# A change to a kernel

A Trainium2 kernel in raw Bass. Each change is traced through the code before it is run; then its result is given, and at the end why.

## The inputs

From the reference program:

~~~python
D_MODEL = 1024
BATCH = 1
SEQ = 1024
DEPTH = 1
CHUNK = 64
POOL_WIDTH = D_MODEL // 2
POOL_WINDOWS = (2, 4, 8, 16)
N_POOL_GROUPS = len(POOL_WINDOWS)
POOL_GROUP = POOL_WIDTH // N_POOL_GROUPS
ATTN_WIDTH = D_MODEL - POOL_WIDTH
HEAD_DIM = 64
N_HEADS = ATTN_WIDTH // HEAD_DIM
Q_BLOCK = 128
IN_WIDTH = POOL_WIDTH + 3 * ATTN_WIDTH + N_HEADS
N_EXPERTS = 32
TOP_K = 4
D_EXPERT = D_MODEL
SWIGLU_LIMIT = 7.0
SWIGLU_ALPHA = 1.702
EXPERT_BLOCK = 128
RMS_EPS = 1e-5
kernel_name = 'hybrid_pool_fox_moe_block'
_drawn_inputs = setup_inputs
def setup_inputs(seed: int = 0) -> dict:
    key = jax.random.key(seed)
    ks = jax.random.split(key, 16)
    f32 = jnp.float32
    L = DEPTH
    def nrm(k, shape, scale):
        return jax.random.normal(k, shape, f32) * scale
    return {
        'x': nrm(ks[0], (BATCH, SEQ, D_MODEL), 1.0),
        'g_mix': 1.0 + nrm(ks[1], (L, D_MODEL), 0.05),
        'w_in': nrm(ks[2], (L, D_MODEL, IN_WIDTH), D_MODEL ** -0.5),
        'b_forget': 2.0 + nrm(ks[3], (L, N_HEADS), 0.5),
        'w_pool': nrm(ks[4], (L, N_POOL_GROUPS, POOL_GROUP, POOL_GROUP), POOL_GROUP ** -0.5),
        'pool_scale': 1.0 + nrm(ks[5], (L, POOL_WIDTH), 0.1),
        'w_out': nrm(ks[6], (L, D_MODEL, D_MODEL), D_MODEL ** -0.5),
        'g_ffn': 1.0 + nrm(ks[7], (L, D_MODEL), 0.05),
        'w_router': nrm(ks[8], (L, D_MODEL, N_EXPERTS), D_MODEL ** -0.5),
        'b_router': nrm(ks[9], (L, N_EXPERTS), 0.01),
        'w_up': nrm(ks[10], (L, N_EXPERTS, D_MODEL, 2 * D_EXPERT), D_MODEL ** -0.5),
        'b_up': nrm(ks[11], (L, N_EXPERTS, 2 * D_EXPERT), 0.01),
        'w_down': nrm(ks[12], (L, N_EXPERTS, D_EXPERT, D_MODEL), D_EXPERT ** -0.5),
        'b_down': nrm(ks[13], (L, N_EXPERTS, D_MODEL), 0.01),
        'g_final': 1.0 + nrm(ks[14], (D_MODEL,), 0.05),
    }
def setup_inputs(seed=0):
    import zlib
    import numpy as np
    out = dict(_drawn_inputs(seed))
    spreads = {}
    factors = {'b_up': 8.0, 'b_down': 8.0}
    for name, (base, spread) in spreads.items():
        noise = np.random.default_rng([zlib.crc32(name.encode()), seed]).standard_normal(out[name].shape)
        drawn = base * np.exp(spread * noise) if base else spread * noise
        out[name] = __import__('jax').numpy.asarray(drawn.astype(out[name].dtype))
    for name, factor in factors.items():
        out[name] = (out[name] * factor).astype(out[name].dtype)
    return out
~~~

## The kernel

This version passes the check below. Parts that the changes do not touch are left out, as marked.

~~~python
from contextlib import ExitStack, nullcontext
import numpy as np
import concourse.bass as bass
from concourse import mybir
F32 = mybir.dt.float32
F32R = mybir.dt.float32r
BF16 = mybir.dt.bfloat16
I32 = mybir.dt.int32
U32 = mybir.dt.uint32
ALU = mybir.AluOpType
ACT = mybir.ActivationFunctionType
AX = mybir.AxisListType
P = 128
D = 1024
S = 1024
KT = D // P
# ... lines 17 to 23 left out
NE = 32
TOPK = 4
EPS = 1e-5
LIMIT = 7.0
ALPHA = 1.702
NEG = -1.0e30
CW = 512
NCH = 6
SLOTS = 160
MAX_ITEMS = 57 + 4
ITEMS = 64
WIDTHS = (128, 136, 152, SLOTS)
# ... lines 36 to 42 left out
    def take(self, name, shape, dt, at=None):
        size = 1
        for n in shape[1:]:
            size *= n
        size *= 2 if dt == BF16 else 4
        off = self.at if at is None else at
        if at is None:
            self.at += (size + 31) // 32 * 32
            assert self.at <= self.end, (name, self.at, self.end)
        return self.nc.alloc_sbuf_tensor_at(name, shape, dt, offset=off)
def build(nc, x, g_mix, w_in, b_forget, w_pool, pool_scale, w_out, g_ffn, w_router, b_router,
          w_up, b_up, w_down, b_down, g_final, ident_in, out):
    ctx = ExitStack()
    with ctx:
        def sem(name):
            return ctx.enter_context(nc.semaphore(name))
# ... lines 59 to 68 left out
        raw = [keep.take(f"weights{i}", [P, KT, CW], F32) for i in range(NCH)]
        raw_r = [keep.take(f"weights{i}_r", [P, KT, CW], F32R, at=raw_at + 4 * KT * CW * i) for i in range(NCH)]
# ... lines 71 to 73 left out
        ident = keep.take("ident", [P, P], F32)
        identb = keep.take("identb", [P, P], BF16)
        one = keep.take("one", [P, 1], F32)
# ... lines 77 to 82 left out
        psum = [ps[:, i * 512:(i + 1) * 512] for i in range(8)]
        psum2 = [ps[:, i * 1024:(i + 1) * 1024] for i in range(4)]
        s_raw = [sem(f"chunk_landed{i}") for i in range(NCH)]
        s_pd = sem("item_chunk_used")
# ... lines 87 to 182 left out
        def quarter(t, q):
            return t[:, 2 * q:2 * q + 2, :]
# ... lines 185 to 196 left out
        with nc.Block() as block:
# ... lines 198 to 291 left out
            def evac(eng, n):
                eng.wait_ge(s_g, n + 1)
                if N_U <= n < N_Q:
                    g, half = divmod(n - N_U, 2)
                    if g >= 2:
                        eng.wait_ge(s_uv, POOL_DONE[g - 2])
                    dst = ubuf[g % 2][:, PAD + half * 512:PAD + half * 512 + 512]
                else:
                    if n >= 4:
                        eng.wait_ge(s_st[n % 4], stored_before(n))
                    dst = stage[n % 4][:]
                if n % 2 == 0:
                    eng.activation(dst, psum[n % 4][:], ACT.Copy).then_inc(s_ge[0], 1)
                else:
                    eng.tensor_copy(dst, psum[n % 4][:]).then_inc(s_ge[1], 1)
# ... lines 307 to 317 left out
            def _(act):
# ... lines 319 to 322 left out
                def squares(i):
# ... lines 324 to 328 left out
                    act.activation(rst[:, i:i + 1], ssq[:, i:i + 1], ACT.Sqrt, bias=epsb[:],
                                   scale=1.0 / D).then_inc(s_sq, 1)
# ... lines 331 to 359 left out
                def pool_out(g):
                    for half in range(2):
# ... lines 362 to 364 left out
                        act.activation(pout[g % 2][:, half * 512:half * 512 + 512], psum[6 + half][:], ACT.Copy,
                                       scale=psc[:, g:g + 1]).then_inc(s_pe, 1)
# ... lines 367 to 385 left out
            def _(dve):
# ... lines 387 to 417 left out
                for half in range(2):
                    dve.wait_ge(s_fa, half + 1)
                    dve.scalar_tensor_tensor(out=fz[:, half * 512:half * 512 + 512], in0=psum[6 + half][0:NH, :], scalar=bfc[:],
                                             in1=fln[:, half * 512:half * 512 + 512], op0=ALU.add, op1=ALU.add).then_inc(s_fv, 1)
                dve.wait_ge(s_fv, 2)
                dve.scalar_tensor_tensor(out=fabs[:], in0=fz[:], scalar=-1.0, in1=fz[:],
                                         op0=ALU.mult, op1=ALU.max).then_inc(s_fv, 1)
                def forget_cumulate():
                    dve.wait_ge(s_fa, 4)
                    dve.scalar_tensor_tensor(out=fabs[:], in0=fz[:], scalar=0.0, in1=fln[:],
                                             op0=ALU.min, op1=ALU.subtract).then_inc(s_fv, 1)
                    dve.wait_ge(s_fv, 4)
                    dve.tensor_scalar(fln[:], fabs[:], -1.0, None, ALU.mult).then_inc(s_fx, 1)
                    dve.wait_ge(s_fx, 1)
                    dve.tensor_tensor_scan(negc[:], fln[:], fln[:], 0.0, ALU.add, ALU.max).then_inc(s_fv, 1)
                dve.wait_ge(s_rc, PAD)
                cnt = 4
                for g in range(NG):
# ... lines 436 to 442 left out
                    for lev in range(g + 1):
# ... lines 444 to 448 left out
                        dve.tensor_tensor(dst[:, PAD:], src[:, PAD:], src[:, PAD - w:PAD + S - w],
                                          ALU.add).then_inc(s_uv, 1)
# ... lines 451 to 454 left out
                    dve.scalar_tensor_tensor(out=other[:, PAD:], in0=src[:, PAD:], scalar=1.0 / w,
                                             in1=u[:, PAD:], op0=ALU.mult, op1=ALU.subtract).then_inc(s_uv, 1)
                    cnt += 1
                    dve.wait_ge(s_uv, cnt)
                    dve.tensor_tensor(src[:, PAD:PAD + w - 1], src[:, PAD:PAD + w - 1], rc[:, 0:w - 1], ALU.mult).then_inc(s_uv, 1)
                    cnt += 1
                    dve.wait_ge(s_uv, cnt)
                    dve.tensor_tensor(other[:, PAD:PAD + w - 1], src[:, PAD:PAD + w - 1],
                                      u[:, PAD:PAD + w - 1], ALU.subtract).then_inc(s_uv, 1)
# ... lines 464 to 468 left out
                for n in range(N_Q, GRP):
# ... lines 470 to 475 left out
                    if n == N_Q + 8:
                        dve.wait_ge(s_nh, 1)
                        dve.tensor_tensor(ncl[:], negc[:], nch[:].bitcast(F32), ALU.subtract).then_inc(s_nl, 1)
# ... lines 479 to 635 left out
        with nc.Block() as block:
            @block.sync
            def _(sp):
# ... lines 639 to 641 left out
                sp.dma_start(gfr[:], g_ffn.to_broadcast([P, D])).then_inc(s_mc, 16)
                for half in range(2):
                    sp.dma_start(raw[4 + half][:], pro_chunks[4 + half]).then_inc(s_wo[half], 16)
# ... lines 645 to 654 left out
            def evac_pt(eng, j, n, parity):
                for tb, k0, blocks in banks(n):
# ... lines 657 to 662 left out
                    if parity == 0:
                        eng.activation(dst, src, ACT.Copy).then_inc(s_E[0], 1)
# ... lines 665 to 667 left out
            def _(act):
                act.sem_inc(s_P[0], P_AHEAD[0])
                act.sem_inc(s_P[1], P_AHEAD[1])
                act.sem_inc(s_E[0], 1)
# ... lines 672 to 677 left out
                def round_y(j, part):
                    act.wait_ge(s_yT[part], j + 1)
                    act.activation(four_tiles(ya_hi, j, part), psum[5 + part][:].rearrange("p (a b t) -> p a b t", a=2, b=2),
                                   ACT.Copy).then_inc(s_yh[part], 1)
                exp(0, 0)
                exp(0, 1)
                with act.Fori(0, NH // 2) as j:
                    for n in range(QT):
# ... lines 686 to 692 left out
                        if n == 5:
                            act.wait_ge(s_mc, 32)
                            act.activation(yp_hi[:, bass.ds(j, 1), :], ypool[:, bass.ds(j, 1), :], ACT.Copy).then_inc(s_oh, 1)
                        if n in (9, 13):
# ... lines 697 to 699 left out
                            act.activation(raw_r[half][:, q, :], raw[4 + half][:, q, :], ACT.Copy).then_inc(s_oh, 1)
                round_y(NH // 2 - 1, INNER)
            @block.vector
            def _(dve):
                dve.sem_inc(s_E[1], 1)
                dve.sem_inc(s_yl[OUTER], 1)
                dve.sem_inc(s_yl[INNER], 1)
                dve.sem_inc(s_Oy, 1)
# ... lines 708 to 715 left out
                def y_rows(j, n):
# ... lines 717 to 719 left out
                    dve.tensor_scalar(ytok[:, qi, h2 * HD:(h2 + 1) * HD], psum[7][:, 0:HD], rrs[:, n:n + 1], None,
                                      ALU.mult).then_inc(s_Oy, 1)
                def rest_y(j, part):
                    dve.wait_ge(s_yh[part], j + 1)
                    dve.tensor_tensor(four_tiles(ya_lo, j, part), psum[5 + part][:].rearrange("p (a b t) -> p a b t", a=2, b=2),
                                      four_tiles(ya_hi, j, part).bitcast(F32), ALU.subtract).then_inc(s_yl[part], 1)
                for n in (0, 1, 2):
                    neg_max(0, n)
                with dve.Fori(0, NH // 2) as j:
                    for n in range(QT):
# ... lines 730 to 743 left out
                        if n == 7:
                            dve.wait_ge(s_oh, 3 * j + 1)
                            dve.tensor_tensor(yp_lo[:, bass.ds(j, 1), :], ypool[:, bass.ds(j, 1), :],
                                              yp_hi[:, bass.ds(j, 1), :].bitcast(F32), ALU.subtract).then_inc(s_ol, 1)
                        if n in (11, 15):
# ... lines 749 to 751 left out
                            dve.tensor_tensor(raw_r[4 + half][:, q, :], raw[4 + half][:, q, :],
                                              raw_r[half][:, q, :].bitcast(F32), ALU.subtract).then_inc(s_ol, 1)
# ... lines 754 to 757 left out
            def _(pe):
                pe.sem_inc(s_T, 6)
                pe.sem_inc(s_O, 4)
# ... lines 761 to 839 left out
        s_dl = sem("disp_landed")
        BIGI = 4096
        DISP_CONSTS = 8 + NFULL + len(WIDTHS)
        xr = [m.take(f"x_res{i}", [P, D], F32) for i in range(2)]
        x2 = [m.take(f"x2_{i}", [P, D], F32) for i in range(4)]
        h2r = [m.take(f"h2_row{i}", [P, D], F32) for i in range(4)]
# ... lines 846 to 854 left out
        sqd = m.take("x2_square_dump", [P, D], BF16)
        rst2 = m.take("x2_rstd", [P, NT], F32)
        gsum = m.take("gate_sum", [P, NT, 2], F32)
        ohe = m.take("one_hot", [P, TOPK, NE], F32)
# ... lines 859 to 864 stand in the diff
        s_x2 = sem("x2_done")
        s_xs = sem("x2_squares")
# ... lines 867 to 877 left out
        s_b0 = sem("b_down_zeroed")
        s_bh = sem("b_down_rounded")
# ... lines 880 to 888 left out
        tbf = m.take("item_base", [P, ITEMS], F32)
        nit = m.take("class_last", [NE, NCLS + 2], I32)
# ... lines 891 to 896 stand in the diff
        gq = m.take("count_over", [NE, NFULL], F32)
        hx = m.take("class_below", [NE, NCLS + 1], F32)
# ... lines 899 to 905 left out
        part = m.take("last_part", [NE, ITEMS], F32)
# ... lines 907 to 913 left out
        xg = m.take("xg", [P, KT, SLOTS], F32)
        gl = m.take("glu", [P, 4, SLOTS], F32)
        sg = m.take("glu_sigmoid", [P, 4, SLOTS], F32)
        ln_ = m.take("lin", [P, 4, SLOTS], F32)
        tm = m.take("glu_lin", [P, 4, SLOTS], F32)
# ... lines 919 to 921 left out
        whi = [m.take(f"w_down_rounded{i}", [P, KT, CW], F32R) for i in range(2)]
        ac = [m.take(f"acc{i}", [P, D], F32, at=raw_at + 4 * D * i) for i in range(NT)]
        uh_at = m.at
        uh = m.take("hidden_r", [P, KT, P], F32R)
# ... lines 926 to 929 left out
        dump = m.take("final_dump", [P, D], BF16, at=rows_at)
        sel = m.take("select", [P, NT, 2 * P], BF16)
        pcol = m.take("position_col", [P, NT], F32)
        selx = m.take("expert_select", [P, P], F32R)
# ... lines 934 to 940 left out
        m.at = yp_at + 4 * 4 * S
        ul_at = m.at
# ... lines 943 to 948 stand in the diff
        s_pc = sem("position_col_done")
        s_sel = sem("select_done")
# ... lines 951 to 955 left out
        s_xe = [sem("xg_even_done"), sem("xg_odd_done")]
        s_gn = sem("gate_next_done")
        s_cur = sem("index_gate_now")
# ... lines 959 to 964 stand in the diff
        s_wb = sem("w_down_rest_done")
        s_rd = sem("rest_products")
        s_uh = sem("hidden_r_done")
        s_ul = sem("hidden_rest_done")
# ... lines 969 to 971 left out
        s_bs = sem("expert_select_done")
# ... lines 973 to 978 left out
        s_fo = sem("final_rows")
        s_fs = sem("final_stored")
# ... lines 981 to 986 stand in the diff
            def last_item(eng):
                return eng.value_load(nit[0:1, NCLS:NCLS + 1], min_val=NCLS - 1, max_val=MAX_ITEMS)
            def by_width(eng, ends, item):
                last_narrow = eng.value_load(nit[0:1, NCLS + 1:], min_val=1, max_val=MAX_ITEMS)
                first = 0
                for w, last, blocks in zip((P, *WIDTHS), (last_narrow, *ends), (1, 2, 2, 2, 2)):
                    with eng.Fori(first, last) as i:
                        item(i, w, blocks)
                    first = last
            def before_last(eng, i, w, n_items):
                return eng.If(i + 1 < n_items) if w == WIDTHS[-1] else nullcontext()
            def x_evac(eng, i, parity, blocks=2):
                for r in range(parity, 4, 2):
                    eng.wait_ge(s_xt, 4 * i + r + 1)
                    for b in range(blocks):
                        dst = xg[:, 2 * r:2 * r + 2, b * P:b * P + BLK[b]]
                        src = psum[4 + r][:, 2 * b * P:2 * (b + 1) * P].rearrange("p (k t) -> p k t", k=2)[:, :, 0:BLK[b]]
                        if parity == 0:
                            last = eng.activation(dst, src, ACT.Copy)
                        else:
                            last = eng.tensor_copy(dst, src)
                    last.then_inc(s_xe[parity], 1)
            @block.sync
            def _(sp):
                for i in range(NT):
# ... lines 1012 to 1014 left out
                    if i == 1:
                        sp.dma_start(wr[:], w_router[0].rearrange("(k p) e -> p k e", p=P)).then_inc(s_mc, 16)
                        sp.dma_start(brr[:], b_router.to_broadcast([P, NE])).then_inc(s_mc, 16)
# ... lines 1018 to 1023 stand in the diff
                e0 = sp.value_load(tab[0:1, 0:1], min_val=0, max_val=NE - 1)
                for c in range(NCH):
                    if c == 1:
                        n_items = sp.value_load(nit[0:1, NCLS - 1:NCLS], min_val=NE, max_val=MAX_ITEMS)
                    sp.dma_start(raw[c][:], item_chunk(e0, c)).then_inc(s_raw[c], 16)
                with sp.Fori(0, n_items - 1) as i:
                    e = sp.value_load(tab[0:1, bass.ds(i + 1, 1)], min_val=0, max_val=NE - 1)
                    for c in range(NCH):
                        sp.wait_ge(s_pd, i * NCH + (c + 1))
                        sp.dma_start(raw[c][:], item_chunk(e, c)).then_inc(s_raw[c], 16)
                sp.wait_ge(s_sd, n_items)
                sp.dma_start(gfin[:], g_final.unsqueeze(0).to_broadcast([P, D])).then_inc(s_gf, 16)
                last = last_item(sp)
                for i in range(NT):
                    if i % 4 == 0:
                        sp.wait_ge(s_pd, last * NCH + (1 + i // 4))
# ... lines 1040 to 1044 left out
            def _(pool):
                pool.iota(ioe[:], pattern=[[1, NE]], base=0, channel_multiplier=0,
# ... lines 1047 to 1053 stand in the diff
                pool.affine_select(out=tri[:], in_=onb[:], pattern=[[1, P]], compare_op=ALU.is_gt, fill=0.0,
                                   base=0, channel_multiplier=-1).then_inc(s_dc, 1)
# ... lines 1056 to 1063 left out
                for q, w in enumerate(WIDTHS[:-1]):
# ... lines 1065 to 1071 left out
                for i in range(NT):
# ... lines 1073 to 1079 left out
                    pool.dma_start(h2g_d[i * P:(i + 1) * P, 0:D], h2r[i % 4][:]).then_inc(s_hs[i % 4], 16)
# ... lines 1081 to 1093 left out
                pool.sem_inc(s_sd, 1)
# ... lines 1095 to 1102 left out
                with pool.Fori(0, n_items - 1) as i:
# ... lines 1104 to 1107 left out
                    for b in range(2):
                        pool.indirect_dma_start(out=acc_d, out_offset=bass.IndirectOffsetOnAxis(ap=ixc[0:BLK[b], b:b + 1], axis=0),
                                                in_=yr[b][0:BLK[b], :], in_offset=None, bounds_check=last_row,
                                                oob_is_err=False, compute_op=ALU.add).then_inc(s_sc, 16)
                    pool.wait_ge(s_sc, i * 32 + 32)
                    pool.sem_inc(s_sd, 1)
                pool.wait_ge(s_cur, n_items + 1)
                pool.wait_ge(s_pd, last * NCH + 3)
# ... lines 1116 to 1128 left out
            def _(act):
                def root(i):
# ... lines 1131 to 1135 left out
                    act.activation(tiny[:, 4:5], tiny[:, 3:4], ACT.Sqrt, bias=epsb[:], scale=1.0 / D).then_inc(s_xs, 1)
                def h2_t(i, b):
# ... lines 1138 to 1140 left out
                    act.activation(h2t[i % 2][:, 4 * b:4 * b + 4, :], psum[4 + b][:].rearrange("p (k t) -> p k t", k=4),
                                   ACT.Copy).then_inc(s_te, 1)
                def h2_rows(i):
                    act.wait_ge(s_xi, i + 1)
                    act.activation(h2r[i % 4][:], h2r[i % 4][:], ACT.Copy, scale=rst2[:, i:i + 1]).then_inc(s_h2, 1)
# ... lines 1146 to 1158 left out
                for i in range(NT):
                    last = act.activation(gall[:, i, :], ex[:, i, :], ACT.Copy, accum_out=gsum[:, i, 0:1])
                last.then_inc(s_ex, 1)
                act.wait_ge(s_gv, 2)
# ... lines 1163 to 1188 stand in the diff
                    act.wait_ge(s_rd, 2 * item + 2)
                    for j in range(4):
                        q = slice(32 * j, 32 * j + 32)
                        last = act.activation(yr[1][0:32, 256 * j:256 * j + 256], psum[1][q, 0:256], ACT.Copy, scale=gc[q, 1:2])
                    return last
                def y_evac(i, w):
# ... lines 1195 to 1198 left out
                    for c in (4, 5):
                        act.wait_ge(s_pd, i * NCH + (c + 1))
                        for q in range(2):
                            last = act.activation(yr[0][:, (c - 4) * 512 + q * 256:(c - 4) * 512 + q * 256 + 256],
                                                  psum[2 * (c % 2)][:, q * 256:q * 256 + 256], ACT.Copy, scale=gc[:, 0:1])
                            if q == 0:
# ... lines 1205 to 1211 stand in the diff
                def row_scale(source, j):
                    if j >= 1:
# ... lines 1214 to 1217 left out
                    act.activation(fs[:, NT + 2 + j:NT + 3 + j], fs[:, j:j + 1], ACT.Sqrt, bias=epsb[:],
                                   scale=1.0 / D).then_inc(s_fa2, 1)
# ... lines 1220 to 1233 left out
            def _(dve):
# ... lines 1235 to 1239 left out
                def residual(i, half):
# ... lines 1241 to 1245 left out
                    dve.tensor_tensor(x2[i % 4][:, c], psum[2 * (i % 2) + half][:], xr[i % 2][:, c], ALU.add).then_inc(s_x2, 1)
                def scaled(i, half):
# ... lines 1248 to 1251 left out
                    dve.tensor_tensor(h2r[i % 4][:, c], x2[i % 4][:, c], gfr[:, c], ALU.mult).then_inc(s_hg, 1)
# ... lines 1253 to 1255 left out
                def choose(i):
# ... lines 1257 to 1259 left out
                    dve.scalar_tensor_tensor(out=lg[:, i, :], in0=psum[6 + i % 2][:, 0:NE], scalar=rst2[:, i:i + 1], in1=brr[:],
                                             op0=ALU.mult, op1=ALU.add).then_inc(s_rv, 1)
# ... lines 1262 to 1271 left out
                    with nc.allow_low_precision(reason="a sum of four values that are 0 or 1, one at most 1"):
                        dve.tensor_reduce(msk[:, i, :], ohe[:].rearrange("p j e -> p e j"), AX.X, ALU.add).then_inc(s_rv, 1)
# ... lines 1274 to 1291 left out
                dve.tensor_tensor(ex[:], lg[:], top8[:, :, 0:1].to_broadcast([P, NT, NE]), ALU.subtract).then_inc(s_gl, 1)
# ... lines 1293 to 1306 left out
                dve.tensor_tensor(ex[:], ex[:], msk[:], ALU.mult).then_inc(s_gv, 1)
# ... lines 1308 to 1332 left out
                dve.tensor_scalar(nit[:, NCLS + 1:], cb[:, 0:1], -1.0, None, ALU.add)
# ... lines 1334 to 1338 left out
                done(dve.scalar_tensor_tensor(out=pm, in0=psum[0][:, 0:NT * NE], scalar=1.0, in1=mk,
                                              op0=ALU.add, op1=ALU.mult))
                dve.tensor_scalar(pm, pm, -1.0, None, ALU.add)
                dve.wait_ge(s_dp, 5)
                done(dve.tensor_copy(tab[:], psum[4][:, 0:ITEMS]))
                done(dve.tensor_scalar(tbf[:], psum[4][:, ITEMS:2 * ITEMS], NOBODY, None, ALU.add))
                dve.sem_inc(s_tb, 1)
                def bias_tables():
                    dve.wait_ge(s_dp, 4)
# ... lines 1348 to 1354 stand in the diff
                dve.sem_inc(s_hf, 1)
                dve.memset(gn[:], 0.0).then_inc(s_gn, 1)
                def position_col(i, blocks):
                    slots = P if blocks == 1 else SLOTS
                    e = dve.value_load(tab[0:1, bass.ds(i, 1)], min_val=0, max_val=NE - 1)
                    dve.wait_ge(s_ip, i + 1)
                    dve.tensor_scalar(pcol[:].unsqueeze(2), posm[:, :, bass.ds(e, 1)], tbf[:, bass.ds(i, 1)], None,
                                      ALU.subtract).then_inc(s_pc, 1)
# ... lines 1363 to 1366 left out
                def index(i, blocks):
                    token = psum[4][:, 0:2 * blocks].rearrange("p (b a) -> p b a", a=2)
                    dve.wait_ge(s_ip, i + 2)
                    dve.tensor_scalar(ixs[:, 0:blocks], token[:, :, 0], float(BIGI), None, ALU.add).then_inc(s_is, 1)
                    dve.wait_ge(s_is, i + 1)
                    dve.tensor_tensor(ixn[:, 0:blocks], ixs[:, 0:blocks], token[:, :, 1], ALU.add).then_inc(s_ix, 1)
                def x_in(i, blocks):
# ... lines 1374 to 1377 left out
                    dve.tensor_copy(gn[:, 0:1], rows[0][:, bass.ds(e + D, 1)]).then_inc(s_gn, 2 // blocks)
                    if blocks == 2:
                        for j in range(4):
                            last = dve.tensor_copy(gn[32 * j:32 * j + 32, 1:2], rows[1][0:32, bass.ds(e + D, 1)])
                        last.then_inc(s_gn, 1)
# ... lines 1383 to 1395 stand in the diff
                    if c in GLU:
                        dve.wait_ge(s_hf, 2 * i + part + 1)
                        for t in range(4):
                            last = dve.tensor_scalar(gl[:, t, 0:w], psum[2 * (c % 2) + t // 2][:, (t % 2) * w:(t % 2 + 1) * w],
                                                     bup[:, 4 * part + t, bass.ds(e, 1)], LIMIT, ALU.add, ALU.min)
                        last.then_inc(s_evd, 1)
                        return
                    for t in range(4):
                        last = dve.tensor_scalar(ln_[:, t, 0:w], psum[2 * (c % 2) + t // 2][:, (t % 2) * w:(t % 2 + 1) * w],
                                                 bup[:, KT + 4 * part + t, bass.ds(e, 1)], LIMIT + 1.0, ALU.add, ALU.min)
                    last.then_inc(s_evd, 1)
                    dve.wait_ge(s_evd, 4 * i + c + 1)
                    dve.scalar_tensor_tensor(out=tm[:, :, 0:w], in0=ln_[:, :, 0:w], scalar=1.0 - LIMIT, in1=gl[:, :, 0:w],
                                             op0=ALU.max, op1=ALU.mult).then_inc(s_tm, 1)
                    dve.wait_ge(s_tm, 2 * i + part + 1)
                    dve.wait_ge(s_sg, 2 * i + part + 1)
                    dve.tensor_tensor(hid[:, 4 * part:4 * part + 4, 0:w], tm[:, :, 0:w], sg[:, :, 0:w],
                                      ALU.mult).then_inc(s_hf, 1)
# ... lines 1414 to 1422 left out
                dve.tensor_copy(gn[:, 0:1], rows[0][:, bass.ds(e + D, 1)]).then_inc(s_gn, 1)
                x_evac(dve, 0, 1, 1)
                dve.wait_ge(s_rw[1], 16)
                dve.wait_ge(s_zy, 2)
                def item(i, w, blocks):
# ... lines 1428 to 1434 stand in the diff
                    dve.wait_ge(s_eva, 2 * i + 2)
                    dve.wait_ge(s_gn, 2 * i + 2)
# ... lines 1437 to 1462 stand in the diff
                    dve.wait_ge(s_fa2, 2 * j + 2)
                    dve.reciprocal(fs[:, 2 * NT + 4 + j:2 * NT + 5 + j], fs[:, NT + 2 + j:NT + 3 + j]).then_inc(s_fr, 1)
                    dve.wait_ge(s_fr, j + 1)
                    dve.scalar_tensor_tensor(out=dst, in0=src, scalar=fs[:, 2 * NT + 4 + j:2 * NT + 5 + j],
                                             in1=gfin[:], op0=ALU.mult, op1=ALU.mult).then_inc(s_fo, 1)
# ... lines 1468 to 1474 left out
                dve.tensor_tensor(yr[1][0:BLK[1], :], yr[1][0:BLK[1], :], arow[1][0:BLK[1], :], ALU.add).then_inc(s_fy, 1)
                for half in range(2):
                    dve.wait_ge(s_pd, last * NCH + (half + 5))
                    h = slice(half * 512, half * 512 + 512)
                    dve.scalar_tensor_tensor(out=yr[0][:, h], in0=psum[2 * half][:], scalar=gc[:, 0:1], in1=arow[0][:, h],
                                             op0=ALU.mult, op1=ALU.add).then_inc(s_fy, 1)
# ... lines 1481 to 1483 left out
            def _(pe):
                pe.wait_ge(s_mc, 32)
                def out_proj(i, half, between):
# ... lines 1487 to 1492 left out
                    for k in range(KT):
                        hi = yp_hi[:, k, tok] if k < 4 else ya_hi[:, k - 4, tok]
                        lo = yp_lo[:, k, tok] if k < 4 else ya_lo[:, k - 4, tok]
# ... lines 1496 to 1547 left out
                    last = pe.matmul(o, tri[:], msk[:, i, :], start=(i == 0), stop=True)
                last.then_inc(s_dp, 1)
# ... lines 1550 to 1556 stand in the diff
                pe.wait_ge(s_dv, N_ROW)
                pe.matmul(psum[4][:, 0:2 * ITEMS], onf[0:NE, :], row2[:].rearrange("e a i -> e (a i)"), start=True,
                          stop=True).then_inc(s_dp, 1)
                def index_product(i, blocks):
                    pe.wait_ge(s_sel, i + 1)
                    for b in range(blocks):
# ... lines 1563 to 1566 left out
                def x_rows_ready(i):
                    for b in range(2):
                        pe.wait_ge(s_rw[b], 16 * i + 16)
                    pe.wait_ge(s_ix, i + 1)
                def x_transpose(k, blocks=2):
                    for b in range(blocks):
                        c = (2 * b + k % 2) * P
                        last = pe.transpose(psum[4 + k // 2][:, c:c + P], rows[b][:, k * P:(k + 1) * P], ident[:])
                    if k % 2 == 1:
                        last.then_inc(s_xt, 1)
                def group(i, w, c):
                    if c == 0:
                        pe.wait_ge(s_eva, 2 * i + 1)
                        pe.wait_ge(s_xe[0], 2 * i + 2)
                        pe.wait_ge(s_xe[1], 2 * i + 2)
                    elif c == 1:
                        pe.wait_ge(s_eva, 2 * i + 2)
                    else:
                        pe.wait_ge(s_evd, 4 * i + c - 1)
                    pe.wait_ge(s_raw[c], 16 * i + 16)
                    for t in range(4):
                        o = psum[2 * (c % 2) + t // 2][:, (t % 2) * w:(t % 2 + 1) * w]
                        for k in range(KT):
# ... lines 1590 to 1595 stand in the diff
                        for j in range(4):
                            c, n = 4 + j // 2, 256 * (j % 2)
                            last = pe.matmul(psum[1][32 * j:32 * j + 32, 0:256], hid[:, k, P:], raw[c][:, k, n:n + 256],
                                             start=(k == 0), stop=False)
                    if part == 1:
                        for j in range(4):
# ... lines 1602 to 1636 stand in the diff
                pe.wait_ge(s_tb, 1)
                ends = class_ends(pe)
# ... lines 1639 to 1641 left out
                for k in range(KT):
                    x_transpose(k, 1)
                pe.wait_ge(s_bt, 1)
                def item(i, w, blocks):
                    group(i, w, 0)
                    group(i, w, 1)
# ... lines 1648 to 1653 stand in the diff
                        x_rows_ready(i + 1)
                    else:
                        with pe.If(i + 1 < n_items):
# ... lines 1657 to 1663 stand in the diff
def kernel(**inputs):
    import concourse.bacc as bacc
# ... lines 1666 to 1672 left out
    args.append(nc.dram_tensor("out_0", (1, S, D), F32, kind="ExternalOutput").ap())
# ... lines 1674 to 1676 left out
~~~

## The check

Each version is built for the chip and then run in the instruction-level simulator with its race detector on. The run must end, and the outputs must be finite and agree with the reference within bounds. A version can fail by a data race, a semaphore race, a deadlock, NaN or inf, wrong values, a read of memory that it has not written, or a refusal by the build. The simulator fills memory that was never written with NaN and refuses most reads of bytes that still belong to an earlier tile.

## Change 1, to the kernel above

~~~diff
--- before.py
+++ after.py
@@ -859,6 +859,7 @@
         gall = m.take("gates_dense", [P, NT, NE], F32)
         bdn = m2.take("b_down_sb", [P, D], F32)
         ioe = m.take("iota_e", [P, NE], F32)
+        bu2 = m.take("b_up_second_part", [P, D], F32)
         s_io = sem("iota_e_set")
         s_xr = [sem(f"x_res_landed{i}") for i in range(2)]
         s_og = sem("out_proj_done")
@@ -891,6 +892,7 @@
         bup = m.take("b_up_t", [P, 2 * KT, NE], F32)
         bdn_at = m.at
         bdn_r = m.take("b_down_split", [P, D], F32R)
+        bur = m.take("b_up_split", [P, D], F32R)
         pme = m.take("expert_rows", [P, NE], F32)
         moe_at = m.at
         sm = m.take("small", [NE, 8], F32)
@@ -943,6 +945,8 @@
         ul = m.take("hidden_rest", [P, KT, P], F32R)
         arow = [m.take(f"acc_rows{b}", [P, D], F32, at=raw_at + 4 * (KT * CW * 2 + D * b)) for b in range(2)]
         yr = [m.take(f"y_rows{b}", [P, D], F32) for b in range(2)]
+        xl = m.take("xg_rest", [P, KT, P], F32R)
+        xh = m.take("xg_rounded", [P, KT, P], F32R)
         BLK = (P, SLOTS - P)
         s_z = sem("rows_select_zeroed")
         s_zy = sem("y_zeroed")
@@ -959,6 +963,9 @@
         s_evd = sem("up_evacuated")
         s_eva = sem("down_evacuated")
         s_sg = sem("sigmoid_done")
+        s_xh = sem("xg_rounded_done")
+        s_xl = sem("xg_rest_done")
+        s_ht = sem("hidden_transposed")
         s_tm = sem("glu_lin_done")
         s_hf = sem("hidden_done")
         s_wa = sem("w_down_rounded")
@@ -981,6 +988,9 @@
         s_po = sem("last_rows_stored")
         s_gf = sem("g_final_landed")
         GLU = (0, 2)
+        def as_rows(t):
+            return t[:].rearrange("p a s -> p (a s)")[:, 0:CW]
+        gl_rows, sg_rows, ln_rows, tm_rows = as_rows(gl), as_rows(sg), as_rows(ln_), as_rows(tm)
         with nc.Block() as block:
             def class_ends(eng):
                 return [eng.value_load(nit[0:1, c:c + 1], min_val=c + 2, max_val=MAX_ITEMS) for c in range(NCLS)]
@@ -1018,6 +1028,8 @@
                         sp.dma_start(bul[:], b_up[0]).then_inc(s_dl, 16)
                         for r in range(2):
                             sp.dma_start(bdn[r * NE:(r + 1) * NE, :], b_down[0]).then_inc(s_dl, 16)
+                            sp.dma_start(bu2[r * NE:(r + 1) * NE, 0:CW], b_up[0, :, CW:D]).then_inc(s_dl, 16)
+                            sp.dma_start(bu2[r * NE:(r + 1) * NE, CW:], b_up[0, :, D + CW:]).then_inc(s_dl, 16)
                 sp.wait_ge(s_ex, 3)
                 sp.dma_start(h2g_d.rearrange("(i p) r -> p i r", p=P)[:, :, D:ROW], gall[:]).then_inc(s_gs, 16)
                 sp.wait_ge(s_tb, 1)
@@ -1047,7 +1059,8 @@
                           allow_small_or_imprecise_dtypes=True).then_inc(s_io, 1)
                 pool.wait_ge(s_io, 1)
                 pool.memset(bdn[2 * NE:, :], 0.0).then_inc(s_b0, 1)
-                pool.wait_ge(s_b0, 1)
+                pool.memset(bu2[2 * NE:, :], 0.0).then_inc(s_b0, 1)
+                pool.wait_ge(s_b0, 2)
                 pool.memset(onf[:], 1.0).then_inc(s_dc, 1)
                 pool.memset(onb[:], 1.0).then_inc(s_dc, 1)
                 pool.wait_ge(s_dc, 2)
@@ -1163,26 +1176,49 @@
                 for i in range(NT):
                     last = act.activation(gall[:, i, :], ex[:, i, :], ACT.Copy, scale=gsum[:, i, 1:2])
                 last.then_inc(s_ex, 1)
-                act.wait_ge(s_b0, 1)
-                act.wait_ge(s_dl, 48)
+                act.wait_ge(s_b0, 2)
+                act.wait_ge(s_dl, 112)
                 act.wait_ge(s_og, 2 * NT)
                 act.activation(bdn_r[:], bdn[:], ACT.Copy).then_inc(s_bh, 1)
+                act.activation(bur[:, 0:CW], bu2[:, 0:CW], ACT.Copy).then_inc(s_bh, 1)
+                act.activation(bur[:, CW:], bu2[:, CW:], ACT.Identity, bias=one[:]).then_inc(s_bh, 1)
                 act.sem_inc(s_eva, 2)
                 act.sem_inc(s_ye, 1)
                 act.wait_ge(s_tb, 1)
                 ends = class_ends(act)
                 n_items = ends[-1]
-                def round_weights(i, c):
+                def round_weights(i, c, quarters=range(4)):
                     act.wait_ge(s_raw[c], 16 * i + 16)
-                    for q in range(4):
-                        act.activation(quarter(whi[c - 4], q), quarter(raw[c], q), ACT.Copy).then_inc(s_wa, 1)
+                    for q in quarters:
+                        act.activation(quarter(whi[c % 2], q), quarter(raw[c], q), ACT.Copy).then_inc(s_wa, 1)
                 def round_hidden(i, part):
                     act.wait_ge(s_hf, 2 * i + part + 2)
                     act.activation(uh[:, 4 * part:4 * part + 4, :], hid[:, 4 * part:4 * part + 4, 0:P], ACT.Copy).then_inc(s_uh, 1)
-                def sigmoids(i, w):
-                    for part, c in enumerate(GLU):
-                        act.wait_ge(s_evd, 4 * i + c + 1)
-                        act.activation(sg[:, :, 0:w], gl[:, :, 0:w], ACT.Sigmoid, scale=ALPHA).then_inc(s_sg, 1)
+                def sigmoid(i, part, w):
+                    act.wait_ge(s_evd, 4 * i + GLU[part] + 1)
+                    act.activation(sg[:, :, 0:w], gl[:, :, 0:w], ACT.Sigmoid, scale=ALPHA).then_inc(s_sg, 1)
+                def narrow_item(i):
+                    act.wait_ge(s_xe[0], 2 * i + 2)
+                    act.wait_ge(s_xe[1], 2 * i + 2)
+                    act.activation(xh[:], xg[:, :, 0:P], ACT.Copy).then_inc(s_xh, 1)
+                    round_weights(i, 2)
+                    sigmoid(i, 0, P)
+                    round_weights(i, 3)
+                    round_hidden(i, 0)
+                    act.wait_ge(s_evd, 4 * i + 3)
+                    act.activation(sg_rows, gl_rows, ACT.Sigmoid, scale=ALPHA).then_inc(s_sg, 1)
+                    act.wait_ge(s_pd, NCH * i + 3)
+                    round_weights(i, 4)
+                    act.wait_ge(s_pd, NCH * i + 4)
+                    round_weights(i, 5, range(2))
+                    act.wait_ge(s_ht, i + 1)
+                    act.activation(uh[:, 4:, :], psum[1][:].rearrange("p (k t) -> p k t", k=4), ACT.Copy).then_inc(s_uh, 1)
+                    round_weights(i, 5, range(2, 4))
+                def wide_item(i, w):
+                    for part in range(2):
+                        sigmoid(i, part, w)
+                        if part == 0:
+                            act.sem_inc(s_wa, 8)
                         round_weights(i, 4 + part)
                         round_hidden(i, part)
                 def y_rest(item):
@@ -1205,7 +1241,10 @@
                                 last.then_inc(s_ye, 2)
                         last.then_inc(s_eva, 1)
                 def item(i, w, blocks):
-                    sigmoids(i, w)
+                    if w == P:
+                        narrow_item(i)
+                    else:
+                        wide_item(i, w)
                     with before_last(act, i, w, n_items):
                         x_evac(act, i + 1, 0, blocks)
                         y_evac(i, w)
@@ -1348,7 +1387,10 @@
                     dve.tensor_copy(bup[:, 0:KT, :], psum[2][:, 0:KT * NE].rearrange("p (t e) -> p t e", t=KT))
                     dve.tensor_scalar(bup[:, KT:, :], psum[2][:, KT * NE:].rearrange("p (t e) -> p t e", t=KT), 1.0, None, ALU.add)
                     dve.tensor_tensor(pme[:], ident[:, 0:NE], ident[:, NE:2 * NE], ALU.add)
-                    dve.wait_ge(s_bh, 1)
+                    dve.wait_ge(s_bh, 3)
+                    dve.tensor_tensor(bur[NE:2 * NE, 0:CW], bu2[NE:2 * NE, 0:CW], bur[NE:2 * NE, 0:CW].bitcast(F32), ALU.subtract)
+                    dve.scalar_tensor_tensor(out=bur[NE:2 * NE, CW:], in0=bu2[NE:2 * NE, CW:], scalar=1.0,
+                                             in1=bur[NE:2 * NE, CW:].bitcast(F32), op0=ALU.add, op1=ALU.subtract)
                     done(dve.tensor_tensor(bdn_r[NE:2 * NE, :], bdn[NE:2 * NE, :], bdn_r[NE:2 * NE, :].bitcast(F32), ALU.subtract))
                     dve.sem_inc(s_bt, 1)
                 dve.sem_inc(s_cur, 1)
@@ -1383,13 +1425,31 @@
                     x_evac(dve, i, 1, blocks)
                 def weight_rest(i, c, quarters):
                     for q in quarters:
-                        dve.wait_ge(s_wa, 8 * i + 4 * (c - 4) + q + 1)
-                        dve.tensor_tensor(quarter(raw_r[c], q), quarter(raw[c], q), quarter(whi[c - 4], q).bitcast(F32),
+                        dve.wait_ge(s_wa, 16 * i + 4 * (c - 2) + q + 1)
+                        dve.tensor_tensor(quarter(raw_r[c], q), quarter(raw[c], q), quarter(whi[c % 2], q).bitcast(F32),
                                           ALU.subtract).then_inc(s_wb, 1)
                 def hidden_rest(i, part):
                     dve.wait_ge(s_uh, 2 * i + part + 1)
                     h = slice(4 * part, 4 * part + 4)
                     dve.tensor_tensor(ul[:, h, :], hid[:, h, 0:P], uh[:, h, :].bitcast(F32), ALU.subtract).then_inc(s_ul, 1)
+                def second_part_rows(i):
+                    dve.wait_ge(s_pd, i * NCH + 3)
+                    dve.wait_ge(s_hf, 2 * i + 2)
+                    dve.tensor_scalar(gl_rows, psum[0][:], LIMIT, None, ALU.min).then_inc(s_evd, 1)
+                    weight_rest(i, 4, range(4))
+                    dve.wait_ge(s_pd, i * NCH + 4)
+                    dve.tensor_scalar(ln_rows, psum[2][:], LIMIT + 1.0, None, ALU.min).then_inc(s_evd, 1)
+                    dve.wait_ge(s_evd, 4 * i + 4)
+                    dve.scalar_tensor_tensor(out=tm_rows, in0=ln_rows, scalar=1.0 - LIMIT, in1=gl_rows,
+                                             op0=ALU.max, op1=ALU.mult).then_inc(s_tm, 1)
+                    dve.wait_ge(s_tm, 2 * i + 2)
+                    dve.wait_ge(s_sg, 2 * i + 2)
+                    dve.tensor_tensor(ln_rows, tm_rows, sg_rows, ALU.mult).then_inc(s_hf, 1)
+                    weight_rest(i, 5, range(2))
+                    dve.wait_ge(s_uh, 2 * i + 2)
+                    dve.tensor_tensor(ul[:, 4:, :], psum[1][:].rearrange("p (k t) -> p k t", k=4), uh[:, 4:, :].bitcast(F32),
+                                      ALU.subtract).then_inc(s_ul, 1)
+                    weight_rest(i, 5, range(2, 4))
                 def evac(i, w, c, e):
                     dve.wait_ge(s_pd, i * NCH + (c + 1))
                     part = c // 2
@@ -1428,7 +1488,13 @@
                     e = dve.value_load(tab[0:1, bass.ds(i, 1)], min_val=0, max_val=NE - 1)
                     with before_last(dve, i, w, n_items):
                         position_col(i + 1, blocks)
+                    if w == P:
+                        dve.wait_ge(s_xh, i + 1)
+                        dve.tensor_tensor(xl[:], xg[:, :, 0:P], xh[:].bitcast(F32), ALU.subtract).then_inc(s_xl, 1)
+                        weight_rest(i, 2, range(3))
                     evac(i, w, 0, e)
+                    if w > P:
+                        dve.sem_inc(s_wb, 8)
                     dve.tensor_copy(selx[:], pme[:, bass.ds(e, 1)].to_broadcast([P, P])).then_inc(s_bs, 1)
                     dve.wait_ge(s_sd, i + 1)
                     dve.wait_ge(s_ye, 4 * i + 1)
@@ -1437,26 +1503,24 @@
                     dve.wait_ge(s_ix, i + 1)
                     dve.tensor_copy(ixc[:], ixn[:])
                     dve.tensor_copy(gc[:], gn[:]).then_inc(s_cur, 1)
+                    if w == P:
+                        weight_rest(i, 2, range(3, 4))
+                        weight_rest(i, 3, range(4))
                     with before_last(dve, i, w, n_items):
                         index(i + 1, blocks)
-                    for c in range(1, 4):
-                        evac(i, w, c, e)
-                        if c == 1:
-                            if w == P:
-                                weight_rest(i, 4, range(4))
-                            hidden_rest(i, 0)
-                        elif c == 2:
-                            if w == P:
-                                weight_rest(i, 5, range(4))
-                        elif w == P:
-                            hidden_rest(i, 1)
-                        else:
-                            for part in range(2):
-                                dve.wait_ge(s_rd, 2 * i + part + 1)
-                                for down in (4, 5):
-                                    weight_rest(i, down, range(2 * part, 2 * part + 2))
-                                if part == 0:
-                                    hidden_rest(i, 1)
+                    evac(i, w, 1, e)
+                    hidden_rest(i, 0)
+                    if w == P:
+                        second_part_rows(i)
+                    else:
+                        evac(i, w, 2, e)
+                        evac(i, w, 3, e)
+                        for part in range(2):
+                            dve.wait_ge(s_rd, 2 * i + part + 1)
+                            for down in (4, 5):
+                                weight_rest(i, down, range(2 * part, 2 * part + 2))
+                            if part == 0:
+                                hidden_rest(i, 1)
                     with before_last(dve, i, w, n_items):
                         x_in(i + 1, blocks)
                 def scaled_rows(dst, src, j):
@@ -1550,7 +1614,7 @@
                 pe.wait_ge(s_dv, N_CLS)
                 pe.matmul(psum[3][0:NE, 0:NCLS], trif[0:NE, 0:NE], cc[:], start=True, stop=True)
                 pe.matmul(psum[3][0:NE, NCLS:2 * NCLS], onf[0:NE, 0:NE], cc[:], start=True, stop=True).then_inc(s_dp, 1)
-                pe.wait_ge(s_dl, 48)
+                pe.wait_ge(s_dl, 112)
                 for t in range(2 * KT):
                     last = pe.transpose(psum[2][:, t * NE:(t + 1) * NE], bul[:, t * P:(t + 1) * P], ident[0:NE, 0:NE])
                 last.then_inc(s_dp, 1)
@@ -1590,6 +1654,43 @@
                             last = pe.matmul(o, raw[c][:, k, t * P:(t + 1) * P], xg[:, k, 0:w],
                                              start=(k == 0), stop=(k == KT - 1))
                     last.then_inc(s_pd, 1)
+                def row_group(i, c):
+                    o, lo = psum[2 * (c % 2)][:], raw_r[c]
+                    pe.wait_ge(s_evd, 4 * i + c - 1)
+                    if c == 2:
+                        pe.wait_ge(s_xl, i + 1)
+                        pe.wait_ge(s_bs, i + 1)
+                    for k in range(KT):
+                        if k % 2 == 0:
+                            pe.wait_ge(s_wb, 16 * i + 4 * (c - 2) + k // 2 + 1)
+                        pe.matmul(o, xh[:, k, :], whi[c % 2][:, k, :], start=(k == 0), stop=False)
+                        pe.matmul(o, xh[:, k, :], lo[:, k, :], start=False, stop=False)
+                        pe.matmul(o, xl[:, k, :], whi[c % 2][:, k, :], start=False, stop=False)
+                    pe.matmul(o, selx[:], bur[:, (c - 2) * CW:(c - 1) * CW], start=False, stop=True).then_inc(s_pd, 1)
+                def narrow_down(i, blocks):
+                    for part in range(2):
+                        for c in (4, 5):
+                            o, lo = psum[2 * (c % 2)][:], raw_r[c]
+                            if part == 0:
+                                pe.wait_ge(s_evd, 4 * i + c - 1)
+                            if c == 4:
+                                pe.wait_ge(s_ul, 2 * i + part + 1)
+                            for k in range(4 * part, 4 * part + 4):
+                                if part == 0:
+                                    x_transpose(k + 4 * (c - 4), blocks)
+                                if k % 2 == 0:
+                                    pe.wait_ge(s_wb, 16 * i + 4 * (c - 2) + k // 2 + 1)
+                                pe.matmul(o, uh[:, k, :], whi[c % 2][:, k, :], start=(k == 0), stop=False)
+                                pe.matmul(o, uh[:, k, :], lo[:, k, :], start=False, stop=False)
+                                pe.matmul(o, ul[:, k, :], whi[c % 2][:, k, :], start=False, stop=False)
+                            if part == 0 and c == 4:
+                                pe.wait_ge(s_hf, 2 * i + 3)
+                                for j in range(4):
+                                    last = pe.transpose(psum[1][:, j * P:(j + 1) * P], ln_rows[:, j * P:(j + 1) * P], ident[:])
+                                last.then_inc(s_ht, 1)
+                            if part == 1:
+                                pe.matmul(o, selx[:], bdn_r[:, (c - 4) * CW:(c - 3) * CW], start=False, stop=True).then_inc(s_pd, 1)
+                    pe.sem_inc(s_rd, 2)
                 def rest_product(i, part):
                     pe.wait_ge(s_hf, 2 * i + part + 2)
                     for k in range(4 * part, 4 * part + 4):
@@ -1602,35 +1703,32 @@
                             last = pe.matmul(psum[1][32 * j:32 * j + 32, 0:256], selx[:, 0:32].bitcast(F32),
                                              bdn_r[:, 256 * j:256 * j + 256].bitcast(F32), start=False, stop=True)
                     last.then_inc(s_rd, 1)
-                def split_down(i, w, blocks, x_next):
+                def wide_down(i, blocks, x_next):
                     for c in (4, 5):
                         pe.wait_ge(s_raw[c], 16 * i + 16)
                     pe.wait_ge(s_bs, i + 1)
                     for part in range(2):
-                        if w > P:
-                            if part == 0:
-                                pe.wait_ge(s_evd, 4 * i + 3)
-                            rest_product(i, part)
+                        if part == 0:
+                            pe.wait_ge(s_evd, 4 * i + 3)
+                        rest_product(i, part)
                         pe.wait_ge(s_ul, 2 * i + part + 1)
                         for c in (4, 5):
                             if part == 0:
                                 pe.wait_ge(s_evd, 4 * i + c - 1)
                             for k in range(4 * part, 4 * part + 4):
                                 if k % 2 == 0:
-                                    pe.wait_ge(s_wa, 8 * i + 4 * (c - 4) + k // 2 + 1)
+                                    pe.wait_ge(s_wa, 16 * i + 4 * (c - 2) + k // 2 + 1)
                                 if part == 0 and x_next:
                                     x_transpose(k + 4 * (c - 4), blocks)
-                                pe.matmul(psum[2 * (c % 2)][:], uh[:, k, :], whi[c - 4][:, k, :], start=(k == 0), stop=False)
-                                pe.matmul(psum[2 * (c % 2)][:], ul[:, k, :], whi[c - 4][:, k, :], start=False, stop=False)
-                    for c, part in ((4, 0), (5, 0), (4, 1), (5, 1)) if w > P else ((4, 0), (4, 1), (5, 0), (5, 1)):
+                                pe.matmul(psum[2 * (c % 2)][:], uh[:, k, :], whi[c % 2][:, k, :], start=(k == 0), stop=False)
+                                pe.matmul(psum[2 * (c % 2)][:], ul[:, k, :], whi[c % 2][:, k, :], start=False, stop=False)
+                    for c, part in ((4, 0), (5, 0), (4, 1), (5, 1)):
                         o = psum[2 * (c % 2)][:]
-                        pe.wait_ge(s_wb, 8 * i + (4 * part + 2 * (c - 3) if w > P else 4 * (c - 3)))
+                        pe.wait_ge(s_wb, 16 * i + 8 + 4 * part + 2 * (c - 3))
                         for k in range(4 * part, 4 * part + 4):
                             pe.matmul(o, uh[:, k, :], raw_r[c][:, k, :], start=False, stop=False)
                         if part == 1:
                             pe.matmul(o, selx[:], bdn_r[:, (c - 4) * CW:(c - 3) * CW], start=False, stop=True).then_inc(s_pd, 1)
-                    if w == P:
-                        pe.sem_inc(s_rd, 2)
                 pe.sem_inc(s_ip, 1)
                 pe.wait_ge(s_z, 3)
                 index_product(0, 1)
@@ -1648,6 +1746,12 @@
                     with before_last(pe, i, w, n_items):
                         pe.wait_ge(s_ye, 4 * i + 1)
                         index_product(i + 1, blocks)
+                    if w == P:
+                        row_group(i, 2)
+                        row_group(i, 3)
+                        x_rows_ready(i + 1)
+                        narrow_down(i, blocks)
+                        return
                     group(i, w, 2)
                     group(i, w, 3)
                     if w < WIDTHS[-1]:
@@ -1657,7 +1761,7 @@
                             x_rows_ready(i + 1)
                             for k in range(KT):
                                 x_transpose(k)
-                    split_down(i, w, blocks, w < WIDTHS[-1])
+                    wide_down(i, blocks, w < WIDTHS[-1])
                 by_width(pe, ends, item)
 _INS = ["x", "g_mix", "w_in", "b_forget", "w_pool", "pool_scale", "w_out", "g_ffn", "w_router", "b_router",
         "w_up", "b_up", "w_down", "b_down", "g_final"]
~~~

### Trace

1. Hunks in order.
   - `bu2` [P,D] F32, 4096 B, from `m`.
   - `bur` [P,D] F32R, 4096 B.
   - `xl` and `xh` [P,KT,P] F32R, 4096 B each, after `yr`.
   - Semaphores `s_xh`, `s_xl`, `s_ht`.
   - `gl_rows`, `sg_rows`, `ln_rows`, `tm_rows`: flat 512-column views of the four [P,4,160] tiles.
   - SP: four more loads on `s_dl`.
   - Pool: `bu2` memset, `s_b0` to 2.
   - ACT: thresholds 2 and 112, two roundings into `bur`, `round_weights` on `whi[c % 2]`, `narrow_item`, `wide_item`.
   - DVE: `bur` rest rows, 16 counts of `s_wa`/`s_wb` per item, `second_part_rows`, new item order.
   - PE: `s_dl` 112, `row_group`, `narrow_down`, `wide_down`.

2. Who writes `bu2`? Pool writes rows 64..127. The DMAs write rows 0..31 and 32..63, columns 0..511 and 512..1023. Increments on `s_dl` are 16 + 2*16 + 4*16 = 112, which equals both waits. `s_b0` reaches 2. ACT therefore reads only written bytes, and the old 48 survives at neither printed wait.

3. Is the bias right? Chunk 2 is the second gate half, and `bur[:, 0:CW]` comes from `b_up[0, :, CW:D]`. Chunk 3 is the second linear half, with `one` added by `ACT.Identity`. Rows 64..127 of the second half become 1, but `pme` is `ident[:,0:NE]+ident[:,NE:2*NE]`, zero in those rows, so `selx` removes them. Rows 32..63 hold (bu2+1) minus the rounded value. DVE waits for `s_bh` 3, and both tensor inputs start at partition 32. The operands are legal.

4. `s_wa` by hand. A narrow item gives 4 chunks of 4, so 16. A wide item gives `sem_inc` 8 plus 8. For i=0, chunk 2 waits 1..4, chunk 3 5..8, chunk 4 9..12, chunk 5 13..16. The wide wait `16*i + 4*(c - 2) + q + 1` begins at 16i+9. Could the jump by 8 overtake old increments? ACT has already passed `y_evac(i-1)` with `s_pd` at 6i, which PE reaches only after consuming every old `whi`. Closed.

5. `s_wb`. The narrow DVE order is c2 q0-2, c2 q3, c3, c4, c5 q0-1, c5 q2-3, matching `16*i + 4*(c - 2) + k // 2 + 1`. A wide item gives 8 plus 8. PE waits for +10, +12, +14, +16, against c4 q0-1, c5 q0-1, c4 q2-3, c5 q2-3. These are equal. The wide `sem_inc(s_wb, 8)` follows `evac(i, w, 0, e)`, whose `s_pd` wait puts the previous item behind it.

6. Can `whi` be overwritten too early? `whi[0]` holds chunk 2, and chunk 4 is rounded after `s_pd` 6i+3. `whi[1]` changes after 6i+4. For the next item, `y_evac` waits for 6i+5 and 6i+6. DVE's reads lie before PE's through `s_wb`. As for `raw[2]`, SP reloads it after 6i+3, when the rest and the products are over.

7. `xh`/`xl`. ACT waits for both `s_xe` at 2i+2, so all eight k blocks of `xg` are in. DVE waits for `s_xh` i+1 and PE for `s_xl` i+1. Narrow items come first in `by_width`, so the counts equal i+1 at item 0, in the middle, and at the last narrow one. Can the next `x_evac` overwrite `xg` under these reads? Its transposes are issued after `row_group`, which waited for `s_xl`. The Trainium skill's TensorE page says matmuls start and complete in program order, so `s_xt` covers the `group` reads too. Closed.

8. The row tiles. `evac` part 0 leaves `s_evd` at 4i+2 and `s_hf` at 2i+2.
   - `gl_rows` is written after `wait_ge(s_hf, 2 * i + 2)`, later than the `tm` and sigmoid reads of `gl`.
   - ACT writes `sg_rows` after `s_evd` 4i+3, itself after DVE's last read of `sg`.
   - `ln_rows` is written over an `ln_` whose reader gave `s_tm` 2i+1, already waited for. It is written again only after `s_tm` 2i+2.
   - PE transposes it after `s_hf` 2i+3. The next `evac` 1 follows `s_pd` 6(i+1)+2.
   - Values: min LIMIT for the gate, min LIMIT+1 and max 1-LIMIT for the linear half that already holds +1.

   The flat view is used by every reader of this part, so the 160-column pitch does no harm.

9. PSUM bank 1. Group 0 leaves t=2,3 there; `evac` 0 clears it at `s_evd` 4i+1. The transposes then fill it. ACT reads at `s_ht` i+1, and DVE reads after `s_uh` 2i+2, so the two readers do not overlap. PE waits for `s_ul` 2i+2 in part 1, before `group(i+1, ..., 0)` writes it again. Bank 0 is reused after 4i+3 and bank 2 after 4i+4. Banks 4..7 take transposes only after `x_rows_ready` has seen `s_ix` i+2, when `index` has read bank 4. The sums in banks 0 and 2 stay open across parts, but nothing else starts a group there.

10. Is there a cycle? For i=0, ACT makes `xh` and rounds c2, needing only `s_xe` and `s_raw`. DVE does q0-2, then `evac` 0 at `s_pd` 1, which PE's group 0 gives. ACT does sigmoid 0 and rounds c3, and DVE does q3 and c3. PE reaches `index_product` before `index(1)` needs it. `evac` 1 leads to hidden part 0. PE finishes c2 at `s_pd` 3; DVE makes `gl_rows`; ACT does the sigmoid and rounds c4; PE reaches `s_pd` 4. DVE finishes c4, `ln_rows` and the product, `s_hf` 3, with no need of `s_ht`. PE runs c4 part 0 and transposes, `s_ht` 1. ACT had already rounded c5 q0-1, so DVE and PE proceed. ACT then gives `s_uh` 2 and rounds q2-3, and part 1 follows. The order is the same for a middle trip. Of Pool's gather waits, lines 1104-1107 are left out.

11. Wide path. `wide_item` keeps the sigmoid, weight, hidden order, and `wide_down` keeps `s_raw`, `s_bs`, `rest_product`. `s_rd` gets 2 per item from either path. With w=P and blocks=2 the next item exists, since only the 160 class can be last.

12. Space grows by 16 KiB per partition. Takes, jumps and ends of `m` are partly left out, so the total cannot be formed. `xl`, `xh` lie behind `ul` and `yr`, past yp_at + 16 KiB, which may cover projection operands. ACT waited for `s_og` 2*NT before writing `bur` and `xh`, and DVE's `xl` follows `s_xh`. `bu2` is written early, at an offset whose surroundings are not printed.

13. Nothing traced fails. The riskiest new access is PE's transpose of `ln_rows` into bank 1 inside `narrow_down`. It is closed by `pe.wait_ge(s_hf, 2 * i + 3)` and, for the reuse, by `s_ul` 2i+2. The doubt left is the unseen space bound. The forecast is a pass.

Verdict before the run: it passes the check (chance of passing: 80 in 100).

### Result

The version passed the check.

## Why change 1 passed

A near version failed with a semaphore race:

~~~text
SemaphoreRace: DVE (I-5633) increments semaphore 237:w_down_rest_done from 496 to 504 and is not ordered after PE (I-7924)'s wait for it >= 494, which can be met by DVE (I-5524) (incremented it to 493), DVE (I-5528) (incremented it to 494) and also by this update: on hardware the wait may pass after either.
~~~

From that version to this one:

~~~diff
--- before.py
+++ after.py
@@ -1216,7 +1216,8 @@
                     round_weights(i, 5, range(2, 4))
                 def wide_item(i, w):
-                    act.sem_inc(s_wa, 8)
                     for part in range(2):
                         sigmoid(i, part, w)
+                        if part == 0:
+                            act.sem_inc(s_wa, 8)
                         round_weights(i, 4 + part)
                         round_hidden(i, part)
@@ -1492,7 +1493,7 @@
                         dve.tensor_tensor(xl[:], xg[:, :, 0:P], xh[:].bitcast(F32), ALU.subtract).then_inc(s_xl, 1)
                         weight_rest(i, 2, range(3))
-                    else:
+                    evac(i, w, 0, e)
+                    if w > P:
                         dve.sem_inc(s_wb, 8)
-                    evac(i, w, 0, e)
                     dve.tensor_copy(selx[:], pme[:, bass.ds(e, 1)].to_broadcast([P, P])).then_inc(s_bs, 1)
                     dve.wait_ge(s_sd, i + 1)
~~~

The easiest place to break was the bulk step on `s_wb` in a wide item. The near version ran `dve.sem_inc(s_wb, 8)` before `evac(i, w, 0, e)`.

The message has DVE going from 496 to 504. 496 is 16*31, so this is item 31. PE's open wait is for at least 494, or 16*30+14. In `wide_down`, `16 * i + 8 + 4 * part + 2 * (c - 3)` gives 494 for item 30, `c` 4, part 1. In `narrow_down` it is chunk 5, second quarter. The wide wait is likely the one. It stands after item 30's transposes, so DVE's `x_evac` does not cover it. The narrow one stands before the last transpose, which `x_evac` does wait for.

The passing version runs `evac` first. Its `dve.wait_ge(s_pd, i * NCH + (c + 1))` is 187 for item 31. PE raises `s_pd` to 187 only in `group(31, ..., 0)`, after all of item 30's waits on `s_wb`, so the step of 8 can meet none of them.

The rule comes from the message: an increment must be ordered after an earlier wait that it could also meet, or after the increments that this wait counted. The order comes from the code.

On a chip. No chip run of this version is shown, and a pass in the simulator leaves that open.

The trace in hindsight. The forecast was right. Step 5 decided it: it names `evac(i, w, 0, e)` and its `s_pd` wait as what puts the previous item behind the step of 8. The near version's message confirms that this order matters. Step 4 asked the same of `s_wa` and closed it by `y_evac`.

The recount agrees on 112 for `s_dl`, 16 per item on both semaphores, +10, +12, +14, +16 in the wide path, and 16 KiB of growth.

Step 12 rested on left-out lines for the space total and for what surrounds `bu2`, and step 10 left the gather waits open. The pass settles these for the build and simulator only. Step 13 named the `ln_rows` transpose as riskiest, while the near failure was on `s_wb`.

To carry over. When one path of a loop replaces several increments by a bulk `sem_inc`, check, for every wait of the previous trip on that semaphore, including those that stand after the last signal the incrementing engine otherwise awaits, that the step is ordered after that wait or after the increments it counted.
